# A change to a kernel

A Trainium2 kernel in raw Bass. Each change is traced through the code before it is run; then its result is given, and at the end why.

## The inputs

From the reference program:

~~~python
D_MODEL = 1024
BATCH = 1
SEQ = 256
DEPTH = 2
N_A = DEPTH // 2
N_B = DEPTH - N_A
N_DENSE = (DEPTH + 1) // 2
N_MOE = DEPTH // 2
GLA_HEADS = 4
GLA_DK = D_MODEL // 2 // GLA_HEADS
GLA_DV = D_MODEL // GLA_HEADS
GLA_QK = GLA_HEADS * GLA_DK
GLA_V = GLA_HEADS * GLA_DV
GLA_GATE_RANK = 16
GLA_GATE_NORM = 16.0
GLA_CHUNK = 64
GLA_IN = 2 * GLA_QK + GLA_V + GLA_GATE_RANK + GLA_V
SB_HEADS = 8
SB_HEAD_DIM = D_MODEL // SB_HEADS
SB_BLOCK = 128
FFN_DIM = 2816
N_EXPERTS = 8
TOP_K = 2
EXPERT_DIM = 3584
RMS_EPS = 1e-6
HEAD_DIM = 64
A_HEADS = 16
A_WIDTH = A_HEADS * HEAD_DIM
DILATED_PAIRS = ((128, 1), (512, 4), (2048, 16))
B_HEADS = D_MODEL // (2 * HEAD_DIM)
B_QK_WIDTH = 2 * B_HEADS * HEAD_DIM
B_V_DIM = 2 * HEAD_DIM
B_WIDTH = B_HEADS * B_V_DIM
IN_WIDTHS = (A_WIDTH, A_WIDTH, A_WIDTH, A_WIDTH,
             B_QK_WIDTH, B_QK_WIDTH, B_WIDTH, B_WIDTH,
             D_MODEL, D_MODEL)
IN_TOTAL = sum(IN_WIDTHS)
ROPE_THETA = 500000.0
ROPE_DIM = HEAD_DIM // 4
def setup_inputs(seed=0):
    out = dict(first_inputs(seed))
    for name, value in second_inputs(seed + 1).items():
        if name != "x":
            out[name + "_2"] = value
    return out
def setup_inputs(seed=0):
    import zlib
    import numpy as np
    out = dict(_drawn_inputs(seed))
    spreads = {}
    factors = {'norm_w_2': 3.996, 'lambda_k1_2': 3.127, 'subln_w_2': 8.0}
    for name, (base, spread) in spreads.items():
        noise = np.random.default_rng([zlib.crc32(name.encode()), seed]).standard_normal(out[name].shape)
        drawn = base * np.exp(spread * noise) if base else spread * noise
        out[name] = jnp.asarray(drawn.astype(out[name].dtype))
    for name, factor in factors.items():
        out[name] = (out[name] * factor).astype(out[name].dtype)
    return out
~~~

## The kernel

This version passes the check below. Parts that the changes do not touch are left out, as marked.

~~~python
import math
from contextlib import ExitStack, nullcontext
import concourse.bass as bass
from concourse import mybir
F32 = mybir.dt.float32
F32R = mybir.dt.float32r
I32 = mybir.dt.int32
ALU = mybir.AluOpType
ACT = mybir.ActivationFunctionType
AX = mybir.AxisListType.X
P = 128
D = 1024
S = 256
TT = S // P
KC = D // P
EPS = 1e-6
SUB_EPS = 1e-5
GLA_H, GLA_DK, GLA_DV, GLA_C, GLA_RANK = 4, 128, 256, 64, 16
GLA_QK, GLA_V = GLA_H * GLA_DK, GLA_H * GLA_DV
N_CHUNK = S // GLA_C
GATE_NORM = 16.0
SB_H, SB_HD = 8, 128
FFN_DIM = 2816
N_EXPERTS, EXPERT_DIM = 8, 3584
N_PAIRS = N_EXPERTS // 2
FC = 256
FFN_STEPS = FFN_DIM // FC
MOE_STEPS = EXPERT_DIM // FC
CAP = P
# ... lines 30 to 36 stand in the diff
EARLY = 14
A_H, A_HD = 16, 64
B_H, B_HD = 8, 64
NEG = -1e30
SLOT = 4 * 512
SPLIT = 3
LINE = 512
FIRST, SECOND = slice(0, SLOT // 2), slice(SLOT // 2, SLOT)
RING, RING_WIDE = 2, 4
WIDE_TILE, FEW_TILE = 2.7, 1.9
EXTRA = 7
CYCLE = (RING_WIDE + 5, RING_WIDE + 6, 0, 1, 2, 3, 4, 5, 6, 7, 8)
MOE_RING = len(CYCLE)
ONCE = RING_WIDE + EXTRA
G_ATTN0, G_FFN0, G_KV, G_ATTN1, G_FFN1, G_HY0, G_HY1 = (KC * i for i in range(7))
G_BGATE = 7 * KC
G_HEAD = G_BGATE + GLA_H
G_SUB = G_HEAD + 2
G_LAST = G_SUB + 2
N_GAINS = G_LAST + KC
_CONST = [("ident", P), ("gains", N_GAINS), ("glamask", P), ("later", P), ("ones", P), ("sbmask", 384), ("upto", P), ("slots", 2 * P),
          ("causal", 384), ("dilneg", 384), ("cos", 16), ("sin", 16), ("before", 64), ("count_on", 16), ("row_at", 5), ("rank_at", 8), ("rank_key", 8), ("expert", 8), ("limit", 8)]
C_AT, _n = {}, 0
for _name, _w in _CONST:
    C_AT[_name] = (_n, _w)
    _n += _w
N_CONST = _n
def room(ctx, nc, name, shape, dt=F32):
    tensor = ctx.enter_context(nc.sbuf_tensor(name, shape, dt))
    rest = -(-(-math.prod(shape[1:]) // 8) * 32) % LINE
    if rest:
        ctx.enter_context(nc.sbuf_tensor(name + "_rest", [P, rest // 4], F32))
    return tensor
class Sem:
    def __init__(self, nc, ctx, name):
        self.sem = ctx.enter_context(nc.semaphore(name))
        self.base = 0
    def at(self, n):
        return self.base + n
    def close(self, n):
        self.base += n
class Sems:
    def __init__(self, K, names):
        self.of = {}
        for n in names:
            shared = names[n] if isinstance(names, dict) else n
            if shared not in K.sems:
                K.sems[shared] = Sem(K.nc, K.ctx, shared)
            self.of[n] = K.sems[shared]
    def __getitem__(self, name):
        return self.of[name].sem
    def at(self, name, n):
        return self.of[name].at(n)
    def close(self, **counts):
        for name, n in counts.items():
            self.of[name].close(n)
class Stream:
    def __init__(self, nc, ctx, prefix, high, low):
        self.nc, self.ctx, self.prefix, self.high, self.low = nc, ctx, prefix, high, low
        self.rounded = ctx.enter_context(nc.semaphore(prefix + "rounded"))
        self.split = ctx.enter_context(nc.semaphore(prefix + "split"))
        self.rounded_first = ctx.enter_context(nc.semaphore(prefix + "rounded_first"))
        self.split_first = ctx.enter_context(nc.semaphore(prefix + "split_first"))
        self.used = ctx.enter_context(nc.semaphore(prefix + "used"))
        self.landing = {}
        self.landed = {}
        self.last = {}
        self.tiles = []
        self.parts = {}
        self.issued = 0
        self.cursor = {"act": 0, "dve": 0}
        self.taken = 0
        self.slot = 0
        self.first_half = None
        self.unsplit = 0
    def splits(self, number):
        return number - self.unsplit
    def sem(self, slot):
        if slot not in self.landing:
            self.landing[slot] = self.ctx.enter_context(self.nc.semaphore(f"{self.prefix}landed_{slot}"))
# ... lines 117 to 139 left out
    def issue(self, sync, splits=None, upto=None):
        splits = self.ahead() if splits is None else splits
        while self.issued < (upto or len(self.tiles)) and self.parts[self.issued][1] <= splits:
            parts, need = self.parts.pop(self.issued)
            if need:
                sync.wait_ge(self.split, self.splits(need))
# ... lines 146 to 148 left out
    def round_tile(self, act, place, memory, landed, value, before, first_half=None):
# ... lines 150 to 159 left out
    def rest_of_tile(self, dve, place, memory, rounded):
# ... lines 161 to 164 left out
        self.nc.vector.tensor_tensor(self.low[:, place, SECOND], memory[:, SECOND], self.high[:, place, SECOND].bitcast(F32),
                                     ALU.subtract).then_inc(self.split, 1)
# ... lines 167 to 184 left out
def build(nc, I, out, stop=None, cap=CAP):
    with ExitStack() as ctx:
        K = Core()
        K.nc, K.I, K.ctx, K.cap = nc, I, ctx, cap
# ... lines 189 to 199 left out
        K.bank = [ctx.enter_context(nc.psum_tensor(f"bank{i}", [P, 512], F32)) for i in range(8)]
# ... lines 201 to 318 left out
def step_order(n):
    order = [("guA", 0), ("guB", 0)]
    for c in range(1, n):
        order += [("guA", c), ("guB", c), ("dn", c - 1)]
# ... lines 323 to 325 left out
    I, wide = K.I, K.slots_wide
# ... lines 327 to 517 left out
    add = dst is None
# ... lines 519 to 603 left out
def block_half(nc, bank, lhs, W, place, t, half, pe, number, turned=None, closed=False):
    for k in range(4):
        if turned and k % 2 == 0:
            turned(k // 2)
        if t == 0 and k % 2 == 0:
            pe.wait_ge(W.split if k else W.split_first, W.splits(number))
# ... lines 610 to 613 left out
def transposes(nc, K, bank, srcs, width=P):
# ... lines 615 to 617 left out
def gla(K, head):
# ... lines 619 to 623 left out
    with ExitStack() as ctx:
        def sb(name, shape):
            return room(ctx, nc, name, shape, F32)
        def sem(name):
            return K.ctx.enter_context(nc.semaphore(name))
# ... lines 629 to 1045 left out
def ffn(K, head):
# ... lines 1047 to 1049 left out
    number = K.t_ffn
    with ExitStack() as ctx:
# ... lines 1052 to 1060 left out
        with nullcontext(K.block) as block:
# ... lines 1062 to 1073 left out
            def _(pe):
                def gate_up(c, half):
                    tile = number["guB" if half else "guA", c]
# ... lines 1077 to 1093 left out
                def down(c, groups, last_group):
                    tile = number["dn", c]
                    pe.wait_ge(f["hT"], f.at("hT", c + 1))
                    for n, t in groups:
                        for part in range(2):
                            if (n, t) == (0, 0):
                                pe.wait_ge(W.split if part else W.split_first, tile + 1)
# ... lines 1101 to 1122 left out
            def _(act):
                def high_turned(c):
                    act.wait_ge(f["tp"], f.at("tp", c + 1))
                    if c >= 2:
                        act.wait_ge(W.used, number["dn", c - 2] + 1)
# ... lines 1128 to 1134 left out
                for c in range(N):
                    if c:
                        high_turned(c - 1)
                    W.prepare(act, "act", number["guA", c] + 1 + SPLIT)
                    for t in range(TT):
                        if t == 0:
                            act.wait_ge(f["gu"], f.at("gu", c + 1))
                        else:
                            act.wait_ge(W.used, number["guB", c] + 1)
# ... lines 1144 to 1146 left out
                    W.prepare(act, "act", number["guB", c] + 1 + SPLIT)
                    if 0 < c < N - 1:
                        W.prepare(act, "act", number["dn", c - 1] + 1 + SPLIT)
                high_turned(N - 1)
                W.prepare(act, "act", number["dn", N - 2] + 1 + SPLIT)
# ... lines 1152 to 1154 left out
            def _(dve):
# ... lines 1156 to 1159 left out
                def add(n, t):
                    if n and t:
                        dve.wait_ge(W.used, number["dn", N - 1] + 1)
# ... lines 1163 to 1172 left out
                for c in range(N):
                    if c:
                        low_turned(c - 1)
                    W.prepare(dve, "dve", number["guA", c] + 1 + SPLIT)
# ... lines 1177 to 1182 left out
                    W.prepare(dve, "dve", number["guB", c] + 1 + SPLIT)
                    if 0 < c < N - 1:
                        W.prepare(dve, "dve", number["dn", c - 1] + 1 + SPLIT)
# ... lines 1186 to 1188 left out
                W.prepare(dve, "dve", number["dn", N - 2] + 1 + SPLIT)
# ... lines 1190 to 1504 left out
                tiles(9)
                stayed(0)
                block_out(3)
                tiles(10)
                stayed(1)
                take_k(2)
                weighed(0)
                weighed(1)
                scaled(2)
                tiles(11)
                tiles(12)
                take_k(3)
                scaled(3)
                block_out(4)
                dropped(2)
                dropped(3)
                tiles(13)
                o_low(0)
                o_low(1)
                tiles(14)
                stayed(2)
                stayed(3)
                block_out(5)
                weighed(2)
                weighed(3)
                tiles(15)
                o_low(2)
                o_low(3)
                tiles(16)
                dve.wait_ge(K.s_wr_high, 1)
                nc.vector.tensor_tensor(K.wr[1][:], K.w_router[:], K.wr[0][:].bitcast(F32), ALU.subtract).then_inc(K.s_wr_low, 1)
                add(0, 0)
                times_row(0, 0)
                add(0, 1)
                times_row(0, 1)
                tiles(17)
                add(1, 0)
                tail.dve(dve, 0)
                add(1, 1)
        K.mm.close(6)
        K.evac_act.close(8)
        K.evac_dve.close(8)
        e.close(turned=8, q_out=4, k_out=4, score=8, ln=4, exp=4, values=4, weights=4, oT_high=4, out=3)
    return tail
def next_tile(K, u):
    j, half = tile_order(20, True)[u]
    return K.I["hy0_tiles"][2 * j + half]
def expert_tile(K, expert, kind, c):
    n = 3 * (c % MOE_STEPS) + ("guA", "guB", "dn").index(kind)
    return K.I["moe_tiles"][bass.ds(expert, 1), n].rearrange("e p n -> (e p) n")
class ExpertSems:
    def __init__(self, nc, ctx, prefix, stream, first, value, scattered_before, put=0, splits=None, free=None, hh_at=None, unsplit=None, memory=None):
        (self.sel, self.gath, self.xh, self.xg, self.silu, self.hid, self.tp, self.hh, self.hT, self.ya, self.yv, self.gps,
         self.gst, self.sc, self.add, self.half) = (
            ctx.enter_context(nc.semaphore(prefix + n)) for n in
            ("chosen", "gathered", "x_rounded", "x", "silu", "hidden", "hiddenT_psum", "hiddenT_rounded", "hiddenT", "y_act",
             "y_dve", "gateT_psum", "gateT", "scattered", "added", "y_half"))
        self.stream, self.first = stream, first
        self.value = value
        self.scattered_before = scattered_before
        self.put = put
        self.splits, self.free, self.hh_at, self.unsplit, self.memory = splits, free, hh_at, unsplit, memory
    def multiplied(self, m):
        return m - self.put if self.put else m
class Round:
    def __init__(self, few_by=None, lead=0, kinds=None):
        N = MOE_STEPS
        self.few = few_by is not None or kinds is not None
        self.few_last = kinds is not None
        if self.few_last:
            self.seq = [(kind, sum(k == kind for k in kinds[:i])) for i, kind in enumerate(kinds)]
        elif self.few:
            span = few_by - lead
            done = [i * N // span for i in range(span + 1)]
            kinds = [0] * lead + [done[i + 1] - done[i] for i in range(span)] + [0] * (2 * N - few_by)
            self.seq = [(kind, sum(k == kind for k in kinds[:i])) for i, kind in enumerate(kinds)]
        else:
            self.seq = [(i // N, i % N) for i in range(2 * N)]
        self.at = {step: i for i, step in enumerate(self.seq)}
        self.last = [self.at[q, N - 1] for q in range(2)]
        self.second = 0 if self.few and not self.few_last else 1
        self.turn_at = 5 if self.few else 2
        self.weigh_at = (1, 3 if self.few_last else 1)
        self.put_at = (8, 4) if lead else (6, 6)
        assert not self.few or self.few_last or self.at[1, self.put_at[1]] < self.at[0, self.put_at[0]]
    def narrow(self, s):
        return self.few and self.seq[s][0] == 1
    def place(self, n, q):
        return n * 2 + (1 - q if self.few and not self.few_last else q)
SCATTERED = ((6, 0, 0), (7, 1, 0), (2, 0, 1), (3, 1, 1))
SCATTERED_INSIDE = ((0, 0, 0), (2, 1, 0), (1, 0, 1), (7, 1, 1))
def moe(K, head):
    nc, W, B = K.nc, K.W, K.bank
    E, N, PAIRS = N_EXPERTS, MOE_STEPS, N_PAIRS
    STEPS = 2 * N
    order = step_order(STEPS)
    PER = len(order)
    number = {u: i for i, u in enumerate(order)}
    assert PER % SPLIT == 0
    LATE = [slot for slot in CYCLE if slot >= SPLIT]
    LAST = PAIRS * PER - 2 * len(LATE)
    rounds = [Round(FEW_BY.get(2 * n), 0 if n else LEAD, LAST_ROUND if n == PAIRS - 1 else None) for n in range(PAIRS)]
    narrow_at = lambda u: u < PAIRS * PER and rounds[u // PER].narrow(order[u % PER][1])
    early = [u for u in range(PER) if not narrow_at(u)][:EARLY]
    transfers = early + [u for u in range(PAIRS * PER + SPLIT) if u not in early]
    done, slot_of, previous = [0.0], [None] * len(transfers), [None] * len(transfers)
    for u in range(len(transfers)):
        done.append(done[-1] + (FEW_TILE if narrow_at(u) else WIDE_TILE))
    free_at = lambda u: done[u + 1] if narrow_at(u) else done[max(0, u - SPLIT + 1)] + WIDE_TILE
    last_in = {}
    for v, u in enumerate(transfers):
        if v <= MOE_RING:
            slot = (CYCLE + (ONCE,))[v]
        elif v < PAIRS * PER:
            slot = min((slot for slot in CYCLE if v < LAST or slot >= SPLIT), key=lambda slot: free_at(last_in[slot]))
        else:
            slot = v - PAIRS * PER
        slot_of[u], previous[u] = slot, last_in.get(slot)
        last_in[slot] = u
        assert previous[u] is None or (previous[u] < u and all(transfers.index(w) < v for w in range(previous[u] + 1)))
    slot_at = lambda u: slot_of[u]
    with ExitStack() as ctx:
        def sb(name, shape, dt=F32):
            return room(ctx, nc, "moe_" + name, shape, dt)
        extra = sb("ring", [P, EXTRA, SLOT])
        slots = K.slots_wide + [(RING_WIDE + i, extra[:, i, :]) for i in range(EXTRA)]
        first = K.t_moe
        posm = sb("slot_of", [P, TT, E + 2])
        gate = sb("gate", [P, TT, E + 2])
        table = sb("table", [1, 2 * E + 1], I32)
        by_place = sb("by_place", [P, 5 * TT * E])
        ahead = sb("ahead", [P, TT, E, E])
        placed = {n: by_place[:, i * TT * E:(i + 1) * TT * E].rearrange("p (t e) -> p t e", t=TT) for i, n in enumerate(("slot_of", "gate", "slot_over"))}
        placed_rows = by_place[:, 3 * TT * E:].rearrange("p (t e c) -> p t e c", t=TT, e=E)
        place_of = ahead[:, 0]
        sel = sb("sel", [P, TT, 2 * P])
        selT = sb("selT", [P, S], F32R)
        with ExitStack() as same_place:
            logitsT = room(same_place, nc, "route_logitsT", [E, S], F32)
        selT_few = sb("selT_few", [P, S])
        slot_gates = sb("slot_gates", [P, 2])
        chosen = sb("chosen", [P, TT, E])
        count = sb("count", [P, 2, TT, E])
        row_gate = sb("row_and_gate", [P, TT, E, 2])
        row_of = sb("row_of_slot", [P, E], I32)
        PUT = E - 2
        summed_rows = K.sems["score"]
        rows_summed = summed_rows.at(4 * TT)
        weighted = sb("sel_weighted", [P, TT, P])
        picked = weighted[:, :, 0:E * E].rearrange("p t (n e) -> p t n e", n=E)
        summed = sb("gate_summed", [P, S])
        rows = K.xn
        xg = K.xT
        sg = sb("silu", [P, 2, FC])
        hid = sb("hidden", [P, 2, FC])
        hT = (sb("hiddenT_high", [P, 2, 2 * P], F32R), sb("hiddenT_low", [P, 2, 2 * P], F32R))
        with ExitStack() as same_place:
            stage = room(same_place, nc, "moe_stage", [P, TT, D])
        y = (sb("y_high", [P, D], F32R), sb("y_low", [P, D], F32R))
        slots.append((ONCE, stage[:].rearrange("p t d -> p (t d)")))
        x_few = K.row_last[:, 0:KC * FEW].rearrange("p (k n) -> p k n", k=KC)
        hT_few = K.row_last[:, KC * FEW:KC * FEW + 2 * P].rearrange("p (s n) -> p s n", s=2)
        planned = len(W.tiles) - first
        assert all(W.tiles[first + u][1] == slot_at(u) for u in range(planned))
        assert early[:planned] == list(range(planned)) and all(previous[u] is None or previous[u] < planned for u in early)
        for v in range(planned, EARLY):
            W.plan([slots[slot_at(early[v])]], tile_parts(expert_tile(K, 0, order[early[v]][0], rounds[0].seq[order[early[v]][1]][1])))
# ... lines 1672 to 1702 left out
        wide_steps = [sum(not rounds[i // STEPS].narrow(i % STEPS) for i in range(n)) for n in range(PAIRS * STEPS + 1)]
        G = ExpertSems(nc, K.ctx, "moe_", W, first, lambda u, n: (W.landing[runs[n * PER + u][1]], runs[n * PER + u][2]), lambda m: False, PUT,
                       splits=lambda n, u: made_splits[over_tile(n, u)], free=lambda n, u: made_free[over_tile(n, u)], hh_at=lambda n, s: wide_steps[n * STEPS + s + 1], unsplit=narrow_tile, memory=lambda n, u: runs[n * PER + u][0])
# ... lines 1706 to 1797 left out
        def turn_bank(s):
            return B[4][:, 0:S] if s == STEPS - 1 else B[6][:, (s % 2) * S:(s % 2 + 1) * S]
        def pe_run(pe, G, n, pair, first_step, late, put=(False, False), beside={}, r=plain):
            F = G.stream
            def few_gate_up(s, half):
                u = number["guB" if half else "guA", s]
                if half == 0:
                    if r.seq[s][1] == 0:
                        pe.wait_ge(*((G.xh, 4 * n + 4) if n else (few_ready.sem, few_ready.at(1))))
                    if s >= 2:
                        pe.wait_ge(G.hid, n * STEPS + s - 1)
# ... lines 1809 to 1816 left out
            def few_down(s):
                u, c = number["dn", s], r.seq[s][1]
                pe.wait_ge(*G.value(u, n))
                pe.wait_ge(G.hT, n * STEPS + s + 1)
# ... lines 1821 to 1828 left out
            def gate_up(s, half):
                if r.narrow(s):
                    return few_gate_up(s, half)
                at = G.first + number["guB" if half else "guA", s]
# ... lines 1833 to 1835 left out
                elif half == 0 and s >= 2:
                    pe.wait_ge(G.hid, n * STEPS + s - 1)
                for k in range(4):
                    kk = 4 * half + k
                    if k % 2 == 0:
                        pe.wait_ge(F.split if k else F.split_first, G.splits(n, at - G.first))
# ... lines 1842 to 1844 left out
            def turn(s):
                pe.wait_ge(G.hid, n * STEPS + s + 1)
                transposes(nc, K, turn_bank(s), [hid[:, s % 2, f * P:(f + 1) * P] for f in range(1 if r.narrow(s) else 2)]).then_inc(G.tp, 1)
            def down(s, halves=(0, 1)):
                if r.narrow(s):
                    return few_down(s) if halves[0] == 0 else None
                at, c = G.first + number["dn", s], r.seq[s][1]
                pe.wait_ge(G.hT, n * STEPS + s + 1)
                for half in halves:
                    for f in range(2):
                        if half == 0:
                            pe.wait_ge(F.split if f else F.split_first, G.splits(n, at - G.first))
# ... lines 1857 to 1863 left out
            def turn_sel(q):
                if G.scattered_before(r.place(n, q)):
                    pe.wait_ge(G.add, 4 * G.multiplied(n * 2 + q))
                pe.wait_ge(G.hid, n * STEPS + r.at[q, r.turn_at])
                last = transposes(nc, K, B[7], [weighted[:, t, :] for t in range(TT)])
                last.then_inc(G.gps, 1)
            def row_and_gate(q):
                if pair == 0:
                    pe.wait_ge(experts_placed.sem, experts_placed.at(2))
                pe.wait_ge(G.hid, n * STEPS + r.at[q, r.put_at[q]])
# ... lines 1874 to 1877 left out
            for s in range(STEPS):
# ... lines 1879 to 1886 left out
                if s == N + 1 and not put[0] and not r.few:
                    pe.wait_ge(G.hT, n * STEPS + N + 1)
                    scatter(pe, G, n * 2)
                if r.few_last and s == r.last[0] + 3:
                    pe.wait_ge(G.gst, 2 * n + 2)
                    scatter(pe, G, 2 * n, SCATTERED_INSIDE)
                if s == STEPS - 1 and late is None:
                    down(s - 1, (0,))
                    turn(s)
                    down(s - 1, (1,))
                elif s == STEPS - 1:
                    late()
                    turn(s)
                    down(s - 1)
                elif s:
                    down(s - 1)
                q, c = r.seq[s]
                if put[q] and c == r.put_at[q]:
                    row_and_gate(q)
                if not put[q] and c == r.turn_at:
                    turn_sel(q)
            down(STEPS - 1)
        def act_run(act, G, n, last_tile, late, put=(False, False), beside={}, r=plain):
            def used(kind, s):
                return n * PER + (G.first + number[kind, s] + 1)
            def split(u):
                if u + SPLIT < last_tile and not G.unsplit(n, u + SPLIT):
                    round_tile(act, G, n, u + SPLIT)
            def turned(s):
                act.wait_ge(G.tp, n * STEPS + s + 1)
                if s >= 2:
                    act.wait_ge(G.stream.used, used("dn", s - 2))
                if r.narrow(s):
                    nc.scalar.activation(hT_few[:, s % 2, :], turn_bank(s)[:, 0:P], ACT.Copy).then_inc(G.hT, 1)
                    return
                nc.scalar.activation(hT[0][:, s % 2, :], turn_bank(s), ACT.Copy).then_inc(G.hh, 1)
            def finished(q):
                m = r.place(n, q)
                act.wait_ge(G.half, m + 1)
                if put[q]:
                    if m >= 2:
                        act.wait_ge(K.s_put, 16 * (m - 1))
                    to, gate_of = stage[:, m % 2, :], slot_gates[:, q:q + 1]
                    if r.few and q:
                        act.wait_ge(G.stream.used, used("dn", r.last[q]))
                        nc.scalar.activation(to[:, 0:512], B[3][:], ACT.Copy, scale=gate_of).then_inc(G.ya, 2)
                        return
                    nc.scalar.activation(to[:, 0:512], B[0][:], ACT.Copy, scale=gate_of).then_inc(G.ya, 1)
                    act.wait_ge(G.stream.used, used("dn", r.last[q]))
                    nc.scalar.activation(to[:, 512:], B[1][:], ACT.Copy, scale=gate_of).then_inc(G.ya, 1)
                    return
                if G.scattered_before(r.place(n, q)):
                    act.wait_ge(G.sc, 4 * G.multiplied(r.place(n, q)))
                if r.few_last and q:
                    act.wait_ge(G.sc, 4)
                    act.wait_ge(G.silu, n * STEPS + r.at[q, r.turn_at + 1] + 1)
                    act.wait_ge(G.stream.used, used("dn", r.last[q]))
                    nc.scalar.activation(stage[:, 0, 0:512], B[3][:], ACT.Copy, scale=slot_gates[:, q:q + 1]).then_inc(G.ya, 1)
                    return
                if G.put:
                    act.wait_ge(summed_rows.sem, rows_summed)
                act.wait_ge(G.silu, n * STEPS + r.at[q, r.turn_at + 1] + 1)
                nc.scalar.activation(y[0][:, 0:512], B[0][:], ACT.Copy, scale=slot_gates[:, q:q + 1]).then_inc(G.ya, 1)
                act.wait_ge(G.stream.used, used("dn", r.last[q]))
                nc.scalar.activation(y[0][:, 512:], B[1][:], ACT.Copy, scale=slot_gates[:, q:q + 1]).then_inc(G.ya, 1)
            for s in range(STEPS):
                q, c = r.seq[s]
                for done in range(2):
                    if s == r.last[done] + 2:
                        finished(done)
                if s:
                    turned(s - 1)
                if s in beside:
                    beside[s](act)
                if put[q] and c == r.put_at[q] + 1:
                    act.wait_ge(G.gst, r.place(n, q) + 1)
                    nc.scalar.activation(slot_gates[:, q:q + 1], B[7][:, 1:2], ACT.Copy)
                if not put[q] and c == r.turn_at + 1:
                    act.wait_ge(G.gst, r.place(n, q) + 1)
                    nc.scalar.activation(summed[:], B[7][:, 0:S], ACT.Copy, accum_out=slot_gates[:, q:q + 1])
                split(number["guA", s])
                act.wait_ge(G.stream.used, used("guB", s))
                if s >= 2:
                    act.wait_ge(G.hid, n * STEPS + s - 1)
                gates = FC // 2 if r.narrow(s) else FC
# ... lines 1972 to 1984 stand in the diff
                if u + SPLIT < last_tile and not G.unsplit(n, u + SPLIT):
                    rest_of_tile(dve, G, n, u + SPLIT)
            def turned(s):
                if r.narrow(s):
                    return
                dve.wait_ge(G.hh, G.hh_at(n, s))
                nc.vector.tensor_tensor(hT[1][:, s % 2, :], turn_bank(s), hT[0][:, s % 2, :].bitcast(F32), ALU.subtract).then_inc(G.hT, 1)
            def weigh(q):
                for t in range(TT):
                    nc.vector.tensor_scalar(weighted[:, t, :], sel[:, t, q * P:(q + 1) * P], placed["gate"][:, t, bass.ds(r.place(pair, q), 1)], None, ALU.mult)
            def finished(q):
                dve.wait_ge(G.silu, n * STEPS + r.at[q, r.turn_at + 1] + 1)
                for half in range(2):
                    cols = slice(512 * half, 512 * (half + 1))
                    dve.wait_ge(G.ya, 2 * r.place(n, q) + half + 1)
                    nc.vector.scalar_tensor_tensor(out=y[1][:, cols], in0=B[half][:], scalar=slot_gates[:, q:q + 1], in1=y[0][:, cols].bitcast(F32),
                                                   op0=ALU.mult, op1=ALU.subtract).then_inc(G.yv, 1)
            for s in range(STEPS):
                if s == N + 1 and not put[0] and not r.few:
                    finished(0)
                if r.few_last and s == r.last[0] + 3:
                    finished(0)
                if r.few_last and s == r.last[0] + 4:
                    scattered(dve, G, 2 * n, SCATTERED_INSIDE)
                if s:
                    turned(s - 1)
                split(number["guA", s])
                if s == 0:
                    first_step()
                if s == N + 1 and not put[0] and not r.few:
                    scattered(dve, G, n * 2)
                q, c = r.seq[s]
                if c == r.weigh_at[q] and not put[q]:
                    weigh(q)
                if s in rows_in:
                    rows_in[s]()
                dve.wait_ge(G.silu, n * STEPS + s + 1)
                if s >= 2:
                    dve.wait_ge(G.tp, n * STEPS + s - 1)
                gates = FC // 2 if r.narrow(s) else FC
                nc.vector.tensor_tensor(hid[:, s % 2, 0:gates], sg[:, s % 2, 0:gates], B[4 + s % 2][:, gates:2 * gates], ALU.mult).then_inc(G.hid, 1)
                if s == STEPS - 1 and late is None:
                    turned(s)
                split(number["guB", s])
                if s == STEPS - 1 and late is not None:
                    late()
                    turned(s)
                if s:
                    split(number["dn", s - 1])
                q, c = r.seq[s]
                if put[q] and c == r.put_at[q]:
                    m = r.place(n, q)
                    dve.wait_ge(G.gps, m + 1)
                    if r.narrow(s):
                        nc.vector.scalar_tensor_tensor(out=row_of[:, m:m + 1], in0=B[7][:, 0:1], scalar=2.0, in1=K.const("row_at")[:, 4:5],
                                                       op0=ALU.mult, op1=ALU.add).then_inc(G.gst, 1)
                    else:
                        nc.vector.tensor_tensor(row_of[:, m:m + 1], B[7][:, 0:1], K.const("row_at")[:, 2:3], ALU.add).then_inc(G.gst, 1)
                if not put[q] and c == r.turn_at:
                    dve.wait_ge(G.gps, r.place(n, q) + 1)
                    nc.vector.tensor_scalar((selT_few if r.few_last and q else selT)[:], B[7][:, 0:S], 0.0, None, ALU.is_gt).then_inc(G.gst, 1)
                if s == r.at[r.second, r.put_at[r.second] if put[r.second] else r.turn_at]:
                    third_step()
            if not put[r.second] and not r.few_last:
                finished(r.second)
            split(number["dn", STEPS - 1])
        def rows_and_gates(dve):
            def then(ins):
                ins.then_inc(K.sems["chain"].sem, 1)
                K.sems["chain"].close(1)
                dve.wait_ge(K.sems["chain"].sem, K.sems["chain"].base)
            flat = lambda x: x.rearrange("p t e -> p (t e)")
            nc.vector.tensor_copy(row_gate[:, :, :, 1], gate[:, :, 0:E])
            then(nc.vector.tensor_tensor_scan(flat(count[:, 0]), K.const("count_on"), flat(chosen[:]), 0.0, ALU.mult, ALU.add))
            then(nc.vector.tensor_tensor(count[:, 1], count[:, 0], chosen[:], ALU.subtract))
            then(nc.vector.scalar_tensor_tensor(out=count[:, 0], in0=count[:, 1], scalar=float(S), in1=posm[:, :, 0:E], op0=ALU.mult, op1=ALU.subtract))
            for t in range(TT):
                ins = nc.vector.tensor_scalar(row_gate[:, t, :, 0], count[:, 0, t, :], K.const("row_at")[:, t:t + 1], None, ALU.add)
            ins.then_inc(rows_numbered.sem, 1)
        rows_numbered, experts_placed = K.sems["lam_dot"], K.sems["lam_exp"]
# ... lines 2065 to 2102 left out
        with nullcontext(K.block) as block:
# ... lines 2104 to 2116 left out
            def _(sync):
                def load(pair, u, src):
# ... lines 2119 to 2125 left out
                    else:
                        sync.wait_ge(W.split, made_splits[n, v])
# ... lines 2128 to 2130 left out
                for pair in range(PAIRS):
                    placed_expert = [0 if m == 1 else sync.value_load(table[0:1, E + 1 + m:E + 2 + m], min_val=0, max_val=E - 1) for m in range(2 * pair, 2 * pair + 2)]
                    for v in range(pair * PER if pair else EARLY, (pair + 1) * PER):
# ... lines 2134 to 2138 left out
                        if pair == PAIRS - 1 and u in [number["guA", ROWS_AT[k]] for k in range(2)]:
                            k = [number["guA", ROWS_AT[k]] for k in range(2)].index(u)
# ... lines 2141 to 2151 left out
            def _(pe):
                gather(pe, G, 0, None, P)
                for pair in range(PAIRS):
                    pe_run(pe, G, pair, pair, lambda: None, (lambda: gather(pe, G, pair + 1, pair * STEPS + STEPS - 1, P + FEW, before=rounds[pair])) if pair < PAIRS - 1 else None,
# ... lines 2156 to 2209 left out
        moe_overflow(K, tail, overflows, table, order, number, slots, run0, previous[:PER], [memory for memory, _, _ in runs[PAIRS * PER:]], lambda dve, G, pair: make_sel(dve, G, pair, slot_numbers[:, P:2 * P], placed["slot_over"]),
# ... lines 2211 to 2220 left out
def moe_overflow(K, tail, overflows, table, order, number, slots, run0, before, memory_after, make_sel, gather, gathered_act, gathered_dve, scatter, scattered,
# ... lines 2222 to 2235 left out
    again_landed, again_high, again_low = (K.ctx.enter_context(nc.semaphore("over_again_" + n)) for n in ("landed", "rounded", "split"))
# ... lines 2237 to 2246 left out
    with nullcontext(K.block) as block:
        @block.sync
        def _(sync):
            def body(pair, n):
                sync.wait_ge(K.W.split, K.W.splits(K.W.taken + 2))
# ... lines 2252 to 2254 left out
                for u, (kind, c) in enumerate(order):
                    if before[u] is not None:
                        sync.wait_ge(F.split, n * PER + (before[u] + 1))
# ... lines 2258 to 2463 left out
    over, now, less, both, at = (ct[:, i, :] for i in range(1, 6))
# ... lines 2465 to 2535 left out
def hybrid(K, layer, head):
# ... lines 2537 to 2558 left out
    with ExitStack() as ctx:
# ... lines 2560 to 2962 left out
        number = {u: v for v, u in enumerate(tiles)}
# ... lines 2964 to 2967 left out
        with nullcontext(K.block) as block:
# ... lines 2969 to 2972 left out
            def _(pe):
# ... lines 2974 to 2976 left out
                def tile(u, lhs, between=None):
                    n = first + number[u]
# ... lines 2979 to 3049 left out
            def _(dve):
# ... lines 3051 to 3057 left out
                def product(name, block_, t):
                    if t == 0:
                        dve.wait_ge(K.mm.sem, K.mm.at(ends.index((name, block_)) + 1))
                    else:
                        dve.wait_ge(W.used, first + number[name, block_, 1] + 1)
# ... lines 3063 to 3138 left out
def weight_tiles(inputs):
    import numpy as np
    I, q = inputs, GLA_QK
# ... lines 3142 to 3158 left out
    arrays["moe_tiles"] = np.stack([np.stack([tiles_of[kind, c] for c in range(MOE_STEPS) for kind in ("guA", "guB", "dn")]) for tiles_of in experts])
# ... lines 3160 to 3213 left out
~~~

## The check

Each version is built for the chip and then run in the instruction-level simulator with its race detector on. The run must end, and the outputs must be finite and agree with the reference within bounds. A version can fail by a data race, a semaphore race, a deadlock, NaN or inf, wrong values, a read of memory that it has not written, or a refusal by the build. The simulator fills memory that was never written with NaN and refuses most reads of bytes that still belong to an earlier tile.

## Change 1, to the kernel above

~~~diff
--- before.py
+++ after.py
@@ -30,7 +30,7 @@
 FEW = P // 2
 RANK_AT = (4, 0, 2, 5, 1, 6, 7, 3)
 NARROW = (0, 2, 4, 7)
-FEW_BY = {0: 24, 2: 24, 4: 24}
+FEW_BY = {0: 24, 2: 26, 4: 26}
 LAST_ROUND = (0, 0, 1) * 7 + (1,) * 7
 LEAD = 2
 NORM_AT = 24
@@ -1972,13 +1972,16 @@
                 nc.scalar.activation(sg[:, s % 2, 0:gates], B[4 + s % 2][:, 0:gates], ACT.Silu).then_inc(G.silu, 1)
                 if s == STEPS - 1 and late is None:
                     turned(s)
-                split(number["guB", s])
+                if not (r.few_last and s == STEPS - 1):
+                    split(number["guB", s])
                 if s == STEPS - 1 and late is not None:
                     late()
                     turned(s)
                 if s:
                     split(number["dn", s - 1])
             finished(r.second)
+            if r.few_last:
+                split(number["guB", STEPS - 1])
             split(number["dn", STEPS - 1])
         def dve_run(dve, G, n, pair, last_tile, first_step, third_step, late, put=(False, False), rows_in={}, r=plain):
             def split(u):
~~~

### Trace

1. Hunks.
 - `FEW_BY` for keys 2 and 4 goes 24 → 26. This rebuilds `Round` for pairs 1 and 2: narrow-step positions, `at`, `last`, slot planning, and the steps that use `B[7]`, `B[3]`, `slot_gates`.
 - `act_run`: in the `few_last` round, `split(number["guB", 27])` moves from the last step to after `finished(r.second)`. It touches `high` places and `rounded`.

2. The new `Round`: N = 14, lead 0, span 26, `done[i] = i*14//26`. It runs 0,0,1,1,2,2,3,3,4,4,5,5,6,7,7,8,8,9,9,10,10,11,11,12,12,13,14. Narrow steps are 1,3,5,7,9,11,12,14,16,18,20,22,24,25, which is 14. Wide steps are 0,2,4,6,8,10,13,15,17,19,21,23,26,27, also 14. `put_at` is (6, 6): at[1,6] = 12 and at[0,6] = 13, so `assert ... self.at[1, self.put_at[1]] < self.at[0, self.put_at[0]]` holds.

3. Does ACT still reach `finished(1)`? last[1] = 25, so `s == r.last[done] + 2` fires at s = 27, inside the loop. `finished(0)` follows the loop. With `place`, q = 1 is m = 2n and q = 0 is m = 2n+1, so the order of `G.half` and `ya` is unchanged.

4. Slot plan: `early` reads only pair 0, which is unchanged. From v = 84 on, transfers run in u order, so every `last_in` is smaller than u. The asserts hold.

5. `B[7]` between the two `row_and_gate` calls. PUT = E-2 = 6, so pairs 1 and 2 put both experts. PE at step s runs `if put[q] and c == r.put_at[q]: row_and_gate(q)`. DVE reads `B[7][:, 0:1]` at the same step; ACT reads `B[7][:, 1:2]` only at `c == r.put_at[q] + 1`, into `slot_gates[:, q:q + 1]`. Is q = 1's gate read before q = 0's product overwrites it?

6. Old schedule (24): narrow steps 1,3,5,6,8,10,11,13..., wide 0,2,4,7,9,12,14. PE writes q = 1 at 11, ACT reads it at at[1,7] = 13, PE writes q = 0 at 14. There PE waits `G.hid, n * STEPS + 14`. The hidden of step 13 needs `G.silu` of step 13, which ACT issues after its copy in the same step. That chain ordered the read before the write.

7. New schedule: PE writes q = 1 at step 12 and q = 0 at step 13, while ACT reads q = 1 at at[1,7] = 14. PE's wait for q = 0 is `G.hid` ≥ 28n+13, the hidden of step 12, hence silu of step 12. ACT's copy stands two steps later in its program. Nothing in that wait covers it.

8. Might the left-out lines of `row_and_gate` (1874 to 1877) close it? They cannot be read here. The reads name the same two columns of `B[7]` for both experts, so the writes target the same place. ACT's copy at 14 comes after `turned(13)`, which needs `G.tp` of step 13. PE's `turn(13)` follows `row_and_gate(0)` in PE program order, since `down(s-1)` and `row_and_gate` occur at s = 13 and later work follows. A wait on ACT's copy there would block forever; without one the two accesses are unordered or reversed. ACT's own wait, `G.gst >= 2n+1`, can be met by the first increment, so ACT is not held for the second product either.

9. Consequence: ACT can read `B[7]` column 1 while PE writes that bank, or read expert q = 0's gates as q = 1's. The Trainium skill's PSUM page says TensorE writing and ScalarE reading one bank and quadrant at once is a collision.

10. The moved split: guB27 = 81 names tile 84, and dn26 = 82 names tile 85. `last_tile` for pair 3 is left out. If it admits them, ACT rounds 85, then 84, while the unchanged DVE order is 84, 85. A counting `rounded` would then let DVE read `high` of tile 84 early. This stays conditional, and lies in a later pair.

11. Does the move alone stop ACT? `finished(1)` waits on `used` of dn27, whose PE work is narrow and does not consume tile 84. No cycle shows.

12. Ranking: the `B[7]` overlap arises in pair 1, first in time, and follows from printed step numbers. It is an unordered PE write against an ACT read, so the race detector should report it before wrong gates reach the output. A hidden wait would make it a hang, less likely.

Verdict before the run: it fails with a data race (chance of passing: 5 in 100).

### Result

The version failed with a data race.

~~~text
PsumBankConflict: PSUM bank conflict (core 0): PE WRITE(bank7) and the earlier DVE READ(bank7) both use PSUM bank 7, partitions 0-31, and nothing orders them: the earlier instruction is DVE instruction #598 and engine PE is only synchronized with DVE instructions through #597.
Prior Instruction I-12254 : DVE TensorScalarPtr wait:S[moe_gateT_psum]>=3 out=[dt.int32@moe_row_of_slot_set+2:[[8, 128], [1, 1]]] in=[dt.float32@bank7_set:[[512, 128], [1, 1]], 2, dt.float32@consts_sb_set+2236:[[2269, 128], [1, 1]]] op0=AluOpType.mult reverse0=False op1=AluOpType.add reverse1=False apply_transpose=False is_tensor_scalar_addr=False is_scalar_tensor_tensor=True is_tensor_tensor_scan=False negate_second_output=False  update:S[moe_gateT]++1
Current Instruction I-7620 :  PE Matmult wait:S[moe_hidden]>=41 out=[dt.float32@bank7_set:[[512, 128], [1, 2]]] in=[dt.float32@moe_by_place_set+54:[[80, 128], [1, 2]], dt.float32@moe_sel_set:[[512, 128], [1, 128]]] start_tensor_calc=True stop_tensor_calc=False tile_size=(128, 128) tile_position=(0, 0) 
~~~

## Trying a fix

Step 7 found the spacing fault. PE's `moe_hidden` >= 41 is 28+13, covering DVE through step 12's hidden product; DVE's `row_of` read (`moe_gateT_psum` >= 3, m = 2) follows it. Q = 1 needs an earlier place, 5, covering both readers. Step 10's reordered rounding needs `dn` 26 moved too.

~~~diff
--- before.py
+++ after.py
@@ -1586,5 +1586,5 @@
         self.turn_at = 5 if self.few else 2
         self.weigh_at = (1, 3 if self.few_last else 1)
-        self.put_at = (8, 4) if lead else (6, 6)
+        self.put_at = (8, 4) if lead else (6, 5)
         assert not self.few or self.few_last or self.at[1, self.put_at[1]] < self.at[0, self.put_at[0]]
     def narrow(self, s):
@@ -1978,9 +1978,10 @@
                     late()
                     turned(s)
-                if s:
+                if s and not (r.few_last and s == STEPS - 1):
                     split(number["dn", s - 1])
             finished(r.second)
             if r.few_last:
                 split(number["guB", STEPS - 1])
+                split(number["dn", STEPS - 2])
             split(number["dn", STEPS - 1])
         def dve_run(dve, G, n, pair, last_tile, first_step, third_step, late, put=(False, False), rows_in={}, r=plain):
~~~

Q = 1 is written and read by DVE at step 11 and by ACT at step 12; PE's next write waits for step 12's hidden product, which follows both. `third_step` stays at 13. ACT's final rounding order becomes 84, 85, 86, matching DVE. The main risk is a left-out wait or bank use tied to the old 24-step spacing; no semaphore count or space total changes. Chance of passing: 77 in 100.

The patched version passed the check.

The pass, not run on a chip, confirms that place 5 cures the order of the `B[7]` uses; `FEW_BY` 26 stays. "Q = 1 needs an earlier place" is too strong: by the printed lines, q = 0 at place 7, step 15, would also order them (not run). "needs `dn` 26 moved too" and the order 84, 85, 86 guess at the left-out `last_tile`; no run tested that hunk alone.

## Why change 1 failed

The Trainium skill's PSUM page gives the rule: a TensorE write and a VectorE read of one bank and quadrant at once collide; readers mostly get wrong data, and such a run completes with status 1004.

With `FEW_BY` 24 the two products stood at steps 11 and 14. PE's second wait then meant the hidden product of step 13, behind the step-11 read in DVE order.

The trace in hindsight. The verdict, the bank and the wait were right, but the blamed reader was not the reported one. Step 7 decided it: steps 12 and 13, wait 28n+13.

Step 12 is false where it names the race "an unordered PE write against an ACT read". The reported pair has the DVE read of `row_of`. Step 5 placed that read at PE's step, yet no step tested it against the wait. By step 8's own order, which rests on left-out loop lines, ACT's copy follows `turn(13)` and thus the write. The first alternative of step 9, that ACT reads while PE writes that bank, would then be false, and the result would be the other expert's gate (not run). The end of step 8, "ACT is not held for the second product either", would be false too: the `G.gst` wait does not hold ACT, but `turned(13)` does.

Step 10's doubt over the moved split was not settled by the first run, which stopped earlier.

To carry over. When a schedule table changes the steps of two uses of one PSUM bank, recompute the second writer's wait and check that each reader of the first use, on every engine, is ordered before the awaited increment, by its place in the incrementing engine's program, where the increment is on a compute instruction or a drain, or through a chain of waits such as ACT's `G.silu`.
